# A change to a kernel

A Trainium2 kernel in raw Bass. Each change is traced through the code before it is run; then its result is given, and at the end why.

## The inputs

From the reference program:

~~~python
D_MODEL = 2048
BATCH = 1
SEQ = 256
DEPTH = 2
FFN_HIDDEN = ((8 * D_MODEL + 3 * 256 - 1) // (3 * 256)) * 256
SC_WIDTH = D_MODEL // 2
SC_KERNEL = 3
DN_HEADS = 8
DN_HEAD_DIM = 128
DN_WIDTH = DN_HEADS * DN_HEAD_DIM
DN_CONV = 4
DN_CHUNK = 64
HY_WIDTHS = [SC_WIDTH, SC_WIDTH, SC_WIDTH, 3 * DN_WIDTH, DN_WIDTH, DN_HEADS, DN_HEADS]
HY_COLS = sum(HY_WIDTHS)
NSA_HEADS = 16
NSA_KV_HEADS = 4
NSA_HEAD_DIM = 128
NSA_KV_WIDTH = NSA_KV_HEADS * NSA_HEAD_DIM
CMP_BLOCK = 32
CMP_STRIDE = 16
CMP_HIDDEN = 2 * NSA_HEAD_DIM
SEL_BLOCK = 64
N_SELECT = 16
WINDOW = 512
SEL_Q_BLOCK = 16
WIN_Q_BLOCK = 128
NSA_WIDTHS = [NSA_HEADS * NSA_HEAD_DIM] + [NSA_KV_WIDTH] * 6 + [3 * NSA_HEADS]
NSA_COLS = sum(NSA_WIDTHS)
ATTN_SCALE = NSA_HEAD_DIM ** -0.5
ROPE_THETA = 10000.0
LN_EPS = 1e-5
NORM_EPS = 1e-6
NEG_INF = -1e30
DEEPNORM_ALPHA = (2 * DEPTH) ** 0.25
DEEPNORM_BETA = (8 * DEPTH) ** -0.25
N_EVEN = (DEPTH + 1) // 2
N_ODD = DEPTH // 2
~~~

The reference program's inputs, by name, type and shape:

~~~text
x: float32 [1, 256, 2048]
positions: int32 [1, 256]
ln_mix_g: float32 [2, 2048]
ln_mix_b: float32 [2, 2048]
ln_ffn_g: float32 [2, 2048]
ln_ffn_b: float32 [2, 2048]
ffn_w_in: float32 [2, 2048, 11264]
ffn_w_out: float32 [2, 5632, 2048]
hy_w_in: float32 [1, 2048, 7184]
sc_conv_w: float32 [1, 3, 1024]
dn_conv_w: float32 [1, 4, 3072]
dn_a_log: float32 [1, 8]
dn_dt_bias: float32 [1, 8]
dn_norm_w: float32 [1, 128]
hy_w_out: float32 [1, 2048, 2048]
nsa_w_in: float32 [1, 2048, 5168]
cmp_pos_k: float32 [1, 32, 128]
cmp_w1_k: float32 [1, 4096, 256]
cmp_w2_k: float32 [1, 256, 128]
cmp_pos_v: float32 [1, 32, 128]
cmp_w1_v: float32 [1, 4096, 256]
cmp_w2_v: float32 [1, 256, 128]
nsa_w_out: float32 [1, 2048, 2048]
~~~

## The kernel

This version passes the check below. Parts that the changes do not touch are left out, as marked.

~~~python
from contextlib import ExitStack
import numpy as np
import concourse.bass as bass
from concourse import mybir
F32 = mybir.dt.float32
F32R = mybir.dt.float32r
I32 = mybir.dt.int32
ALU = mybir.AluOpType
ACT = mybir.ActivationFunctionType
AX = mybir.AxisListType
ds = bass.ds
P = 128
D = 2048
KT = D // P
SEQ = 256
NT = SEQ // P
# ... lines 17 to 19 left out
CH = 512
# ... lines 21 to 28 left out
NCG = NCMP * NG
CMPH = 2 * DH
# ... lines 31 to 35 left out
TWO_PI_2 = float(np.float32(2 * np.pi - 6.28125))
TWO_PI_3 = float(2 * np.pi - 6.28125 - TWO_PI_2)
# ... lines 38 to 44 left out
class Plan:
    def __init__(self):
        self.slab, self.chunk = {}, {}
        s = c = 0
        for name, slabs, chunks in (
            ("z0", 4, 1), ("ba", 1, 1), ("z1", 4, 1), ("qkv", 24, 6), ("sc", 24, 6), ("out0", 16, 0),
            ("ffn0", 88, 22), ("fout0", FT, 0),
            ("kc", 4, 1), ("gates", 1, 1), ("vc", 4, 1), ("w1", 8, 2), ("kv", 16, 4), ("q", 16, 4), ("out1", 16, 0),
            ("ffn1", 88, 22), ("fout1", FT, 0),
        ):
            self.slab[name], self.chunk[name] = s, c
            s, c = s + slabs, c + chunks
# ... lines 57 to 63 stand in the diff
    with ctx:
        def sem(name):
            return ctx.enter_context(nc.semaphore(name))
        place = [16512]
        def sb(name, shape, dt=F32, offset=None):
            size = 4 * int(np.prod(shape[1:]))
            if offset is None:
                offset = place[0]
# ... lines 72 to 77 left out
        xt_hi = sb("xt_hi", [P, KT, SEQ], F32R)
        xt_lo = sb("xt_lo", [P, KT, SEQ], F32R)
# ... lines 80 to 84 left out
        yt = sb("yt", [P, KT, SEQ])
# ... lines 86 to 132 left out
        yt_flat = yt[:, :, :].rearrange("p a t -> p (a t)")
# ... lines 134 to 170 left out
        blk_lo = [sb(f"blk_lo{b}", [P, blk_w], F32R, offset=blk_at[b] + 4 * D) for b in range(2)]
        bank = [ctx.enter_context(nc.psum_tensor(f"bank{n}", [P, 512], F32)) for n in range(8)]
        def pair(c):
            return bank[2 * (c % 2)], bank[2 * (c % 2) + 1]
        slab_in = [sem(f"slab_in{n}") for n in range(RAW_SLOTS)]
        w_hi_ready, w_lo_ready = sem("w_hi_ready"), sem("w_lo_ready")
        half_used = sem("half_used")
        a_hi_ready, a_lo_ready = sem("a_hi_ready"), sem("a_lo_ready")
# ... lines 179 to 185 stand in the diff
        var_ready, std_ready, nmr_ready, x_normed = sem("var_ready"), sem("std_ready"), sem("nmr_ready"), sem("x_normed")
        xt_hi_ready, xt_lo_ready = sem("xt_hi_ready"), sem("xt_lo_ready")
        stage_free, silu_done = sem("stage_free"), sem("silu_done")
        hid_ready = sem("hid_ready")
        first_whole = sem("first_whole")
        ident_ready, out_ready = sem("ident_ready"), sem("out_ready")
        for_act, for_pe, from_act, gb_free = sem("for_act"), sem("for_pe"), sem("from_act"), sem("gb_free")
        block = ctx.enter_context(nc.Block())
        def pair(c):
            return bank[2 * (c % 2)], bank[2 * (c % 2) + 1]
        K, n_uses = {}, 0
        def uses(names):
            nonlocal n_uses
# ... lines 199 to 205 stand in the diff
        uses([("ktok", hh) for hh in range(2)] + [("vtok", t, hh) for t in range(NT) for hh in range(2)])
        for t, hh in units:
            uses([("row", t, hh), ("beta", t, hh), ("kk", t, hh), ("kq", t, hh)])
        uses([("eT", t, hh) for t, hh in units])
        for n in range(1, len(BLOCKS)):
            uses([("g", t, n, hh) for t, hh in units])
            for t, hh in units:
                uses([("x", t, n, hh)] + [("t", t, n, hh)] * (n < len(BLOCKS) - 1))
        for t in range(NT):
            if t:
                for hh in range(2):
                    uses([("ks", hh), ("qs", hh)])
            uses([("v", t, hh) for hh in range(2)])
            for hh in range(2):
                uses([("o", t, hh)] + [("s", hh)] * (t == 0))
            uses([("y", t, hh) for hh in range(2)])
        uses([("xT", 1, u) for u in range(8)])
        uses([("ffn", 0, n) for n in range(2 * FFN // CH)])
        uses([("xT", 2, u) for u in range(8)])
        uses([("gates",), ("kh",), ("kcmp",), ("kcmpT",), ("vh",), ("vcmp",)])
        uses([("kv", b, a) for b in range(2) for a in range(2)])
        for g in range(NG):
            uses([("q", 2 * g + a) for a in range(2)])
            for t in range(NT):
                uses([("c", g, t)] + [("s", g, t, b, k) for b in range(2) for k in range(t + 1)])
                uses([("cT", g, t)] + [("pT", g, t, b, k) for b in range(2) for k in range(t + 1)])
                uses([("co", g, t)] + [("po", g, t, b) for b in range(2)] + [("oT", g, t)])
        uses([("xT", 3, u) for u in range(8)])
        uses([("ffn", 1, n) for n in range(2 * FFN // CH)])
        def sp_bank(name):
            return bank[4 + K[name] % 4]
        def wait_sp(eng, name, i=None, per=0):
            eng.wait_ge(sp_ready[K[name] % 4], at(K[name] // 4 + 1, i, per // 4))
        def wait_sp_read(eng, name):
            eng.wait_ge(sp_free[K[name] % 4], K[name] // 4 + 1)
        chunk_end = {}
        for name, m in (("ba", 0), ("z0", 1), ("z1", 1), ("qkv", 6), ("sc", 6), ("ffn0", 22), ("gates", 0), ("kc", 1), ("vc", 1), ("w1", 2),
                        ("kv", 4), ("q", 4), ("ffn1", 22)):
            for n in range(m or 1):
                chunk_end[C[name] + n] = 2 * S[name] + (8 * (n + 1) if m else 2)
# ... lines 246 to 259 left out
        def _(sp):
            def slab(s, src, view, i=None, per=0):
                if s >= RAW_SLOTS:
                    sp.wait_ge(w_lo_ready, at(2 * (s - RAW_SLOTS) + 2, i, 2 * per))
                sp.dma_start(view(raw[:, s % RAW_SLOTS, :]), src).then_inc(slab_in[s % RAW_SLOTS], 16)
            def as_in(v):
                return v.rearrange("p (k n) -> p k n", k=4)
            def cols(w, quad, col):
                return w[quad * 512:(quad + 1) * 512, col].rearrange("(k p) n -> p k n", p=P)
            def small(name, w):
                lo = w.shape[-1] - P
                slab(S[name], w[:, lo:lo + P].rearrange("(k p) n -> p k n", p=P),
                     lambda v: v.rearrange("p (k n) -> p k n", k=KT))
            def chunk(s, w, col, i=None, per=0):
                for quad in range(4):
                    slab(s + quad, cols(w, quad, col), as_in, i, per)
            def outer(name, w, n):
                with sp.Fori(0, n // 4) as i:
                    for j in range(4):
                        slab(S[name] + j, w[ds(i * 512 + j * P, P), :], lambda v: v, i, 4)
            def ffn(name, layer):
                w = ffn_w_in[layer]
                for j in range(2):
                    chunk(S[name] + 4 * j, w, slice(j * FFN, j * FFN + CH))
                with sp.Fori(0, 5) as i:
# ... lines 285 to 297 stand in the diff
            for j in range(2):
                for n, lo in enumerate((SC, 2 * SC, 0)):
                    chunk(S["sc"] + 12 * j + 4 * n, w, slice(lo + j * CH, lo + (j + 1) * CH))
            outer("out0", hy_w_out[0], KT)
            ffn("ffn0", 0)
            if stop != "l0":
                w = nsa_w_in[0]
                for b, name in enumerate(("kc", "vc")):
                    chunk(S[name], w, slice(2048 + b * CH, 2048 + (b + 1) * CH))
                    if b == 0:
                        small("gates", w)
                for b, w1 in enumerate((cmp_w1_k, cmp_w1_v)):
                    for q in range(4):
                        slab(S["w1"] + 4 * b + q, w1[0][q * 1024:(q + 1) * 1024, :].rearrange("(l p) n -> p l n", p=P),
                             lambda v: v.rearrange("p (l n) -> p l n", l=8))
                for n in range(4):
                    chunk(S["kv"] + 4 * n, w, slice(3072 + n * CH, 3072 + (n + 1) * CH))
                for j in range(4):
                    chunk(S["q"] + 4 * j, w, slice(j * CH, (j + 1) * CH))
                outer("out1", nsa_w_out[0], KT)
                ffn("ffn1", 1)
            for n in range(2 * NT):
                sp.wait_ge(out_ready, n + 1)
                rows, col = slice(n // 2 * P, (n // 2 + 1) * P), slice(n % 2 * D // 2, (n % 2 + 1) * D // 2)
                sp.dma_start(out[0, rows, col], x[:, n // 2, col]).then_inc(out_done, 16)
            sp.wait_ge(out_done, 16 * 2 * NT)
        @block.gpsimd
        def _(pool):
# ... lines 326 to 336 left out
            pool.affine_select(out=ident[:, :], in_=ident[:, :], pattern=[[-1, P]], compare_op=ALU.not_equal, fill=1.0,
                               base=0, channel_multiplier=1).then_inc(ident_ready, 1)
# ... lines 339 to 349 left out
            pool.memset(half_pi[:, :], float(np.pi / 2)).then_inc(consts, 1)
            pool.dma_start(misc_w[:, 0:96], dn_conv_w).then_inc(small_in, 16)
            pool.dma_start(misc_w[:, 96:120], sc_conv_w).then_inc(small_in, 16)
            pool.dma_start(norm_w, bcast(dn_norm_w[0], DH)).then_inc(small_in, 16)
            pool.dma_start(misc_w[:, 120:128], bcast(dn_a_log[0], DNH)).then_inc(small_in, 16)
            pool.dma_start(misc_w[:, 128:136], bcast(dn_dt_bias[0], DNH)).then_inc(small_in, 16)
            def layer_norm(n, g, b):
# ... lines 357 to 359 left out
                for a, v in enumerate((g, b)):
                    pool.dma_start(gb[:, a, :], bcast(v, D)).then_inc(gb_in, 16)
                pool.dma_start(lnT[:, :, :], ln_by_feature[:, n, :, :]).then_inc(gb_in, 16)
                pool.wait_ge(gb_in, 48 * (n + 1))
                last = 2 * DEPTH - 1 if stop != "l0" else 1
                if n < last:
                    for bk in range(4):
                        wait_sp(pool, ("xT", n + 1, 4 + bk))
# ... lines 368 to 373 left out
            if stop != "l0":
# ... lines 375 to 380 left out
                for t in range(NT):
                    pool.dma_start(misc_w[:, 64 + t:65 + t].bitcast(I32), positions[0][t * P:(t + 1) * P].rearrange("(p a) -> p a", a=1)).then_inc(nsa_in, 16)
                pool.dma_start(misc_w[0:NCG, 66:67].bitcast(I32), end_positions).then_inc(nsa_in, 16)
                pool.dma_start(misc_w[:, 0:64], bcast(inv_freq, DH // 2)).then_inc(nsa_in, 16)
                for b, p in enumerate((cmp_pos_k, cmp_pos_v)):
                    pool.dma_start(posT[:, b, :], p).then_inc(nsa_in, 16)
            layer_norm(1, ln_ffn_g[0], ln_ffn_b[0])
            if stop != "l0":
                for b, w in enumerate((cmp_w2_k, cmp_w2_v)):
                    pool.dma_start(w2[:, b, :, :], w[0].rearrange("(k p) n -> p k n", p=P)).then_inc(w2_in, 16)
                layer_norm(2, ln_mix_g[1], ln_mix_b[1])
                layer_norm(3, ln_ffn_g[1], ln_ffn_b[1])
        total_slabs = S["kc"] if stop == "l0" else S["fout1"] + FT
        LEAD = 3
# ... lines 395 to 397 left out
        def outer_src(name):
            return hT if name[0] == "f" else qT if name == "out1" else yt
        @block.scalar
        def _(act):
            h_next = [0]
            def halves(count, i=None, per=0):
                for _ in range(count):
                    h = h_next[0]
                    if h >= 2 * total_slabs:
                        return
                    src, slot = half_of(h)
                    if h % 2 == 0:
                        act.wait_ge(slab_in[h // 2 % RAW_SLOTS], at(16 * (h // 2 // RAW_SLOTS + 1), i, 2 * per))
                    if h >= HL_SLOTS:
                        act.wait_ge(half_used, at(h - HL_SLOTS + 1, i, per))
                    act.activation(w_hi[:, slot, :], src, ACT.Copy).then_inc(w_hi_ready, 1)
                    h_next[0] += 1
            def loop_over(n, per_halves, body):
                with act.Fori(0, n) as i:
                    body(i)
                h_next[0] += (n - 1) * per_halves
            def chunk_in(c, i=None, per=0):
                act.wait_ge(half_used, at(chunk_end[c], i, 16 * per))
# ... lines 421 to 433 stand in the diff
                    if q < LEAD - 1:
                        halves(1)
            def outer(name, n):
                src = outer_src(name)
                def split(kt, i=None):
                    act.wait_ge(half_used, at(2 * (S[name] + kt) - 6, i, 8))
                    col = kt if i is None else ds(i * 4 + kt, 1)
                    s_ = src[:, col, :]
                    act.activation(a_hi[:, kt % 4, :], s_, ACT.Copy).then_inc(a_hi_ready, 1)
                def quad(kt, i=None):
# ... lines 444 to 448 left out
                loop_over(n // 4 - 1, 8, lambda i: quad(0, i))
                quad(n - 4)
# ... lines 451 to 466 left out
            def ffn(layer):
                c0, k0 = C[f"ffn{layer}"], K[("ffn", layer, 0)]
                n_sg = layer * (FFN // CH)
# ... lines 470 to 476 left out
                def put_hT(k, f, i=None):
                    for a in range(2):
                        act.wait_ge(sp_ready[(k + a) % 4], at((k + a) // 4 + 1, i, 1))
                        col = slice(f + 2 * a, f + 2 * a + 2) if i is None else ds(i * 8 + f + 2 * a, 2)
                        dst = hT[:, col, :]
                        act.activation(dst, bank[4 + (k + a) % 4][:, :].rearrange("p (a t) -> p a t", a=2),
                                       ACT.Copy).then_inc(sp_free[(k + a) % 4], 1)
# ... lines 484 to 489 left out
                        gate(c0 + 2 + 2 * n, 1 + n, i)
                        put_hT(k0 + 2 * n, 4 * n, i)
                        halves(8, i, 32)
                loop_over(5, 32, body)
                put_hT(k0 + 20, 40)
                for a in range(2):
                    act.wait_ge(sp_free[(k0 + 20 + a) % 4], (k0 + 20 + a) // 4 + 1)
# ... lines 497 to 510 stand in the diff
                c = C[f"z{j}"]
                b = chunk_in(c)
                for t in range(NT):
                    ins = act.activation(z_tok[:, t, 4 * j:4 * j + 4, :], b[t][:, :].rearrange("p (h d) -> p h d", h=4), ACT.Silu)
                ins.then_inc(pair_free[c % 2], 1)
            def qkv_turn(i):
                for j in range(2):
# ... lines 518 to 521 left out
                    for n in range(2):
                        ins = act.activation(conv_in[:, j, 2 * n:2 * n + 2, :],
                                             b[n][:, :].rearrange("p (f t) -> p f t", f=2), ACT.Copy)
# ... lines 525 to 533 left out
            def norm(u):
# ... lines 535 to 537 left out
                act.activation(norm_q, sp_bank(("norm", u))[:, :].rearrange("p (h d) -> p h d", h=4),
                               ACT.Sqrt, bias=eps_nm[:, :]).then_inc(sp_free[K[("norm", u)] % 4], 1)
            act.wait_ge(consts, 3)
            soft, expA = sm[:, 9, :], misc_w[:, 120:128]
            for j in range(2):
                for n in range(3):
# ... lines 544 to 563 left out
                    if n == 0:
# ... lines 565 to 567 left out
                        for a in range(2):
                            ins = act.activation(conv_in[:, j, 2 * a:2 * a + 2, :],
                                                 b[a][:, :].rearrange("p (f t) -> p f t", f=2), ACT.Copy)
# ... lines 571 to 576 left out
            wait_sp_read(act, ("ba",))
            done(act.activation(sm[:, 2, :].rearrange("p (t h) -> p t h", t=NT), sm[:, 0:2, 0:8], ACT.Sigmoid))
            def put(name, dst, n=512):
                wait_sp(act, name)
                act.activation(dst, sp_bank(name)[:, 0:n].rearrange("p (h d) -> p h d", h=4), ACT.Copy)\
                   .then_inc(sp_free[K[name] % 4], 1)
# ... lines 583 to 595 left out
            for t in range(NT):
# ... lines 597 to 603 left out
                for hh in range(2):
                    put(("y", t, hh), yt[:, 8 + 4 * hh:12 + 4 * hh, t * P:(t + 1) * P])
# ... lines 606 to 609 left out
            split_xt(1)
# ... lines 611 to 614 left out
            def rotary_tables():
                act.wait_ge(for_act, 15)
                for r, n in ((slice(0, P), slice(0, 2)), (slice(0, NCG), slice(2, 3))):
# ... lines 618 to 623 left out
            split_xt(2)
            for n, kv in enumerate(("kc", "vc")):
                if n:
                    halves(2)
                    c = C["gates"]
                    act.activation(gates_out, chunk_in(c)[0][:, 0:SEQ], ACT.Copy).then_inc(pair_free[c % 2], 1)
                halves(8)
                if n:
                    wait_sp(act, ("gates",))
                    act.activation(gates, last_cols(("gates",), 3 * NH), ACT.Sigmoid).then_inc(sp_free[K[("gates",)] % 4], 1)
                c = C[kv]
                b = chunk_in(c)
                for a in range(2):
                    ins = act.activation(kcT[:, n, 2 * a:2 * a + 2, :], b[a][:, :].rearrange("p (f t) -> p f t", f=2), ACT.Copy)
# ... lines 638 to 640 left out
            def put_hT(name):
                wait_sp(act, name)
                act.activation(cmp_hT[:, :, 0:NCG], sp_bank(name)[:, 0:128].rearrange("p (k n) -> p k n", k=2)[:, :, 0:NCG],
                               ACT.Copy).then_inc(sp_free[K[name] % 4], 1)
# ... lines 645 to 655 left out
            def rope_stage(c):
                b = chunk_in(c)
                act.wait_ge(for_act, n_for[0])
                for t in range(NT):
                    ins = act.activation(rope_in[:, t, :], b[t][:, :], ACT.Copy)
                ins.then_inc(pair_free[c % 2], 1)
                n_for[0] += 1
            for n in range(4):
# ... lines 664 to 670 left out
                if n == 1:
                    name = ("vcmp",)
                    wait_sp(act, name)
                    act.activation(vcmp[0:NCMP], sp_bank(name)[0:NCMP, :].rearrange("p (g d) -> p g d", g=NG), ACT.Copy)\
                       .then_inc(sp_free[K[name] % 4], 1)
                c = C["kv"] + n
                if n % 2 == 0:
                    rope_stage(c)
                    continue
                b = chunk_in(c)
                for t in range(NT):
                    ins = act.activation(vs[:, n // 2, t, :], b[t][:, :], ACT.Copy)
# ... lines 683 to 700 left out
            def probs_T(g, t):
                name = ("cT", g, t)
                wait_sp(act, name)
                act.activation(pT_cmp[0:NCMP], sp_bank(name)[0:NCMP, :], ACT.Copy).then_inc(sp_free[K[name] % 4], 1)
                for b in range(2):
                    for k in range(t + 1):
                        name = ("pT", g, t, b, k)
                        wait_sp(act, name)
                        act.activation(pT_buf[b][:, k, :], sp_bank(name)[:, :], ACT.Copy).then_inc(sp_free[K[name] % 4], 1)
# ... lines 710 to 735 left out
            split_xt(3)
# ... lines 737 to 739 left out
        def _(dv):
# ... lines 741 to 750 left out
            def mark():
                marks[0] += 1
                return dv.memset(sm[:, 0, marks[0] % 16:marks[0] % 16 + 1], 0.0)
# ... lines 754 to 757 left out
            def halves(count, i=None, per=0):
                for _ in range(count):
                    h = h_next[0]
                    if h >= 2 * total_slabs:
                        return
                    src, slot = half_of(h)
                    dv.wait_ge(w_hi_ready, at(h + 1, i, per))
                    dv.tensor_tensor(w_lo[:, slot, :], src, w_hi[:, slot, :].bitcast(F32), ALU.subtract)\
                      .then_inc(w_lo_ready, 1)
                    h_next[0] += 1
# ... lines 768 to 773 left out
                h_next[0] += (n - 1) * per_halves
            def chunk_in(c, i=None, per=0):
                dv.wait_ge(half_used, at(chunk_end[c], i, 16 * per))
                return pair(c)
            def chunk_staged(c, i=None, per=0):
                dv.wait_ge(pair_free[c % 2], at(c // 2 + 1, i, per))
            def bc(ap, n):
                return ap.unsqueeze(1).to_broadcast([ap.shape[0], n, ap.shape[-1]])
# ... lines 782 to 798 stand in the diff
                        for a in range(2):
                            kt = 2 * u + a
                            src = sp_bank(name)[:, a * SEQ:(a + 1) * SEQ]
                            ins = dv.tensor_scalar(yt[:, kt, :], src, lnT[:, 0, kt:kt + 1], lnT[:, 1, kt:kt + 1],
                                                   ALU.mult, ALU.add)
                        ins.then_inc(sp_free[K[name] % 4], 1)
                    if q < LEAD:
                        halves(1)
                    dv.wait_ge(xt_hi_ready, 4 * m + q + 1)
                    v = slice(4 * q, 4 * q + 4)
                    dv.tensor_tensor(xt_lo[:, v, :], yt[:, v, :], xt_hi[:, v, :].bitcast(F32), ALU.subtract)\
                      .then_inc(xt_lo_ready, 1)
            def outer(name, n):
                src = outer_src(name)
                def split(kt, i=None):
# ... lines 814 to 816 left out
                    dv.tensor_tensor(a_lo[:, kt % 4, :], s_, a_hi[:, kt % 4, :].bitcast(F32), ALU.subtract)\
                      .then_inc(a_lo_ready, 1)
                def quad(kt, i=None):
# ... lines 820 to 824 left out
                loop_over(n // 4 - 1, 8, lambda i: quad(0, i))
                quad(n - 4)
            def ln(n, last=False):
# ... lines 828 to 830 left out
                else:
                    dv.wait_ge(x_in_sem, 16 * NT)
                def add(t):
                    for c in range(4):
                        v = x[:, t, c * CH:(c + 1) * CH]
                        ins = dv.scalar_tensor_tensor(v, v, ALPHA, bank[4 * t + c][:, :], ALU.mult, ALU.add)
                    own(ins)
                def moments(t):
                    for c in range(4):
                        ins = dv.bn_stats(stats[:, t, c, :], x[:, t, c * CH:(c + 1) * CH])
# ... lines 841 to 848 left out
                def result(t):
                    for c in range(2):
                        v, w = x[:, t, c * D // 2:(c + 1) * D // 2], slice(c * D // 2, (c + 1) * D // 2)
                        own(dv.scalar_tensor_tensor(v, v, mv[:, t, 0:1], gb[:, 0, w], ALU.subtract, ALU.mult))
# ... lines 853 to 856 left out
                dv.wait_ge(half_used, 2 * (S[name] + (FT if n % 2 else KT)))
# ... lines 858 to 860 left out
                if last:
                    dv.wait_ge(gb_in, 48 * (n + 1))
# ... lines 863 to 866 left out
            def ffn(layer):
                c0, k0 = C[f"ffn{layer}"], K[("ffn", layer, 0)]
                n_hid = layer * (FFN // CH)
# ... lines 870 to 876 left out
                        ins = dv.tensor_tensor(hid[:, t, :], b[t][:, :], sg[:, t, :], ALU.mult)
                        ins.then_inc(hid_ready if t else pair_free[c % 2], 1)
                halves(16)
                up(c0 + 1, k0, True)
                def body(i):
                    for n in range(2):
                        halves(16, i, 32)
                        up(c0 + 3 + 2 * n, k0 + 2 + 2 * n, False, i)
# ... lines 885 to 895 stand in the diff
                    for f in range(4):
                        wv = w(f, taps - 1 - tap)
                        if tap == 0:
                            ins = dv.tensor_scalar(dst[:, f, :], src[:, f, :], wv, None, ALU.mult)
                        else:
                            ins = dv.scalar_tensor_tensor(dst[:, f, tap:], src[:, f, 0:SEQ - tap], wv, dst[:, f, tap:],
                                                          ALU.mult, ALU.add)
                    if tap < taps - 1:
# ... lines 904 to 931 left out
            for j in range(2):
# ... lines 933 to 948 left out
                else:
                    wait_sp_read(dv, ("ba",))
# ... lines 951 to 959 left out
                for a in range(2):
                    v = conv_out[:, 2 * a:2 * a + 2, :].rearrange("p f t -> p (f t)")
                    ins = dv.tensor_tensor(yt[:, 4 * j + 2 * a:4 * j + 2 * a + 2, :].rearrange("p f t -> p (f t)"), v, b[a][:, :], ALU.mult)
# ... lines 963 to 965 left out
            b = sp_bank(name)
# ... lines 967 to 969 left out
            dv.tensor_tensor(kdec, b[:, 16:24], gc_[:, 0:8], ALU.subtract).then_inc(sp_free[K[name] % 4], 1)
            dv.wait_ge(sp_free[K[name] % 4], K[name] // 4 + 1)
# ... lines 972 to 983 left out
            def sp_out(ins, name):
                ins.then_inc(sp_free[K[name] % 4], 1)
            def sp4(name):
                return sp_bank(name)[:, :].rearrange("p (h d) -> p h d", h=4)
            def heads_of(t, hh):
                return slice(8 * t + 4 * hh, 8 * t + 4 * hh + 4)
# ... lines 990 to 993 left out
            for t, hh in units:
# ... lines 995 to 1012 left out
                to_pe(dv.tensor_tensor(X, bc(ident[:, :], 4), E, ALU.subtract), ("m", t, 0, hh))
            for t, hh in units:
# ... lines 1015 to 1017 left out
                sp_out(dv.tensor_tensor(T, bc(ident[:, :], 4), sp4(name), ALU.subtract), name)
                to_pe(dv.tensor_tensor(E, AT, bc(blk_mask[:, 1, :], 4), ALU.mult), ("m", t, 1, hh))
            for n in range(1, len(BLOCKS)):
                for t, hh in units:
                    Dt, AT, E, T, X, G = tiles_of(t, hh)
                    wait_sp(dv, ("x", t, n, hh))
                    if n < len(BLOCKS) - 1:
                        wait_sp(dv, ("t", t, n, hh))
                        sp_out(dv.tensor_tensor(X, X, sp4(("x", t, n, hh)), ALU.subtract), ("x", t, n, hh))
                        sp_out(dv.tensor_tensor(T, T, sp4(("t", t, n, hh)), ALU.subtract), ("t", t, n, hh))
                        to_pe(dv.tensor_tensor(E, AT, bc(blk_mask[:, n + 1, :], 4), ALU.mult), ("m", t, n + 1, hh))
                    else:
                        sp_out(dv.tensor_tensor(X, X, sp4(("x", t, n, hh)), ALU.subtract), ("x", t, n, hh))
            for t in range(NT):
                heads = [heads_of(t, hh) for hh in range(2)]
                tiles = [tiles_of(t, hh) for hh in range(2)]
                for hh in range(2):
                    Dt, AT, E, T, X, G = tiles[hh]
                    ins = dv.tensor_tensor(T, v_tok[:, t, 4 * hh:4 * hh + 4, :], over(beta[:, heads[hh]], DH), ALU.mult)
                    if t == 0:
                        to_pe(ins, ("rhs", t, hh))
                        continue
# ... lines 1040 to 1049 left out
                    to_pe(mark(), ("rhs", t, hh))
# ... lines 1051 to 1074 left out
            mark().then_inc(gb_free, 1)
            outer("out0", KT)
            ln(0)
            split_xt(1)
            mark().then_inc(gb_free, 1)
# ... lines 1080 to 1083 left out
            split_xt(2)
            halves(3)
            dv.wait_ge(nsa_in, 16 * 6)
            rows = [(slice(0, P), slice(0, 2)), (slice(0, NCG), slice(2, 3))]
            for r, n in rows:
# ... lines 1089 to 1092 left out
                own(dv.tensor_scalar(tv, av, float(1 / (2 * np.pi)), ROUND, ALU.mult, ALU.add))
                own(dv.tensor_scalar(tv, tv, ROUND, None, ALU.subtract))
# ... lines 1095 to 1102 left out
            def block_sum(b):
                chunk_staged(C["vc" if b else "kc"])
                for hf in range(2):
                    lo = slice(16 * hf, 16 * hf + 16)
# ... lines 1107 to 1112 left out
            def block_lo(b):
                dv.tensor_tensor(blk_lo[b][:, 0:blk_n], yt_flat[:, 0:blk_n], blk_hi[b][:, 0:blk_n].bitcast(F32), ALU.subtract)\
# ... lines 1115 to 1138 left out
            kb = sp_bank(name)
            rows_ = slice(0, NCG)
# ... lines 1141 to 1158 left out
            def put_T(k, dst):
                for a in range(2):
                    dv.wait_ge(sp_ready[(k + a) % 4], (k + a) // 4 + 1)
                    dv.tensor_copy(dst(a), bank[4 + (k + a) % 4][:, :].rearrange("p (h t) -> p h t", h=2)).then_inc(sp_free[(k + a) % 4], 1)
            for b in range(2):
                halves(8)
                if b == 0:
                    name = ("kcmpT",)
                    wait_sp(dv, name)
                    sp_out(dv.tensor_copy(kcmpT[:, 0:NCG], sp_bank(name)[:, 0:NCG]), name)
                rope(C["kv"] + 2 * b)
                halves(8)
                put_T(K[("kv", b, 0)], lambda a: ksT[:, b, 2 * a:2 * a + 2, :])
# ... lines 1172 to 1176 left out
            def scores(g, t):
# ... lines 1178 to 1182 left out
                v = sp_bank(name)[:, 0:HPG * NCMP].rearrange("p (h n) -> p h n", h=HPG)
# ... lines 1184 to 1186 left out
                for b in range(2):
                    v = sc_buf[b][:, 0:HPG * kn].rearrange("p (h n) -> p h n", h=HPG)
                    hp = HPG // (t + 1)
                    for k in range(t + 1):
# ... lines 1191 to 1193 left out
                        sp_out(dv.scalar_tensor_tensor(v[:, hp * k:hp * k + hp, :], sp_bank(name)[:, :].rearrange("p (h n) -> p h n", h=hp),
# ... lines 1195 to 1208 left out
            def branches(g, t):
# ... lines 1210 to 1221 left out
                mark().then_inc(for_pe, 1)
            halves(8)
            rope(C["q"])
            for g in range(NG):
                n = 1 if g < NG - 1 else 0
                halves(n)
                put_T(K[("q", 2 * g)], lambda a: qT[:, 4 * g + 2 * a:4 * g + 2 * a + 2, :])
# ... lines 1229 to 1244 left out
            mark().then_inc(gb_free, 1)
            outer("out1", KT)
            ln(2)
            split_xt(3)
            mark().then_inc(gb_free, 1)
# ... lines 1250 to 1252 left out
        def _(pe):
            n_pe = [0]
            def sp_use(name, i=None, per=0):
                k = K[name]
                if k >= 4:
                    pe.wait_ge(sp_free[k % 4], at(k // 4, i, per // 4))
                return bank[4 + k % 4]
            def sp_done(ins, name):
                ins.then_inc(sp_ready[K[name] % 4], 1)
            def handed(name):
                pe.wait_ge(for_pe, FP[name])
            def used(ins, h=None):
                ins.then_inc(half_used, 1)
            def passes(dst, l_hi, l_lo, r_hi, r_lo, start, stop, shared=False):
                pe.matmul(dst, l_hi, r_hi, start=start, stop=False, skip_group_check=shared)
# ... lines 1268 to 1278 stand in the diff
                    for a in range(2):
                        for t in range(NT):
                            ins = pe.transpose(b[:, a * SEQ + t * P:a * SEQ + (t + 1) * P],
                                               x[:, t, (2 * u + a) * P:(2 * u + a + 1) * P], ident[:, :])
                    sp_done(ins, name)
            def slab_in_chunk(s, quad, b, by_token, i, per, m, after):
                if m is not None:
                    pe.wait_ge(xt_lo_ready, 4 * m + quad + 1)
                for hf in range(2):
                    h = 2 * (s + quad) + hf
                    pe.wait_ge(w_lo_ready, at(h + 1, i, 2 * per))
                    for kk in range(2):
                        kt = 4 * quad + 2 * hf + kk
                        cols = slice(kk * CH, (kk + 1) * CH)
                        hi, lo = w_hi[:, h % HL_SLOTS, cols], w_lo[:, h % HL_SLOTS, cols]
                        if by_token:
                            for t in range(NT):
                                v = slice(t * P, (t + 1) * P)
                                ins = passes(b[t][:, :], xt_hi[:, kt, v], xt_lo[:, kt, v], hi, lo, kt == 0, kt == KT - 1)
                        else:
                            for f in range(4):
                                v = slice(f * P, (f + 1) * P)
                                ins = passes(b[f // 2][:, f % 2 * SEQ:(f % 2 + 1) * SEQ], hi[:, v], lo[:, v],
                                             xt_hi[:, kt, :], xt_lo[:, kt, :], kt == 0 and f % 2 == 0, kt == KT - 1, True)
                    used(ins)
                    if 2 * quad + hf + 1 in (after or {}):
                        after[2 * quad + hf + 1]()
            def chunk(s, c, by_token, i=None, per=0, between=None, m=None, after=None):
                if c >= 2:
                    pe.wait_ge(pair_free[c % 2], at(c // 2, i, per // 2))
                b = pair(c)
                if between:
                    after = {2: between}
                for quad in range(4):
                    slab_in_chunk(s, quad, b, by_token, i, 4 * per, m, after)
            def small(s, c):
                if c >= 2:
                    pe.wait_ge(pair_free[c % 2], c // 2)
                b = pair(c)[0]
                for hf in range(2):
                    h = 2 * s + hf
                    pe.wait_ge(w_lo_ready, h + 1)
                    for kk in range(KT // 2):
                        kt = hf * (KT // 2) + kk
                        cols = slice(kk * P, (kk + 1) * P)
                        ins = passes(b[:, 0:SEQ], w_hi[:, h % HL_SLOTS, cols], w_lo[:, h % HL_SLOTS, cols],
                                     xt_hi[:, kt, :], xt_lo[:, kt, :], kt == 0, kt == KT - 1)
                    used(ins)
# ... lines 1327 to 1332 left out
            def outer(name, n, layer):
                for b in range(4):
                    last = max(k for k in ks_before[name] if k % 4 == b)
                    pe.wait_ge(sp_free[b], last // 4 + 1)
# ... lines 1337 to 1339 left out
                def tile(kt, tokens, i=None):
                    pe.wait_ge(a_lo_ready, at(A0[name] + kt + 1, i, 4))
                    for hf in range(2):
                        h = 2 * (S[name] + kt) + hf
                        pe.wait_ge(w_lo_ready, at(h + 1, i, 8))
                        for cc in range(2):
                            cols = slice(cc * CH, (cc + 1) * CH)
                            for t in tokens:
                                v = slice(t * P, (t + 1) * P)
                                ins = passes(bank[4 * t + 2 * hf + cc][:, :], a_hi[:, kt % 4, v], a_lo[:, kt % 4, v],
                                             w_hi[:, h % HL_SLOTS, cols], w_lo[:, h % HL_SLOTS, cols],
# ... lines 1351 to 1366 left out
            def ffn(layer):
                s0, c0 = S[f"ffn{layer}"], C[f"ffn{layer}"]
                n_hid = layer * (FFN // CH)
# ... lines 1370 to 1379 left out
                for n in range(2):
                    chunk(s0 + 4 * n, c0 + n, True, m=None if n else 2 * layer + 1)
                with pe.Fori(0, 5) as i:
                    for n in range(2):
                        chunk(s0 + 8 + 8 * n, c0 + 2 + 2 * n, True, i, 4, lambda: hidden_T(n, n_hid + n + 1, i))
                        chunk(s0 + 12 + 8 * n, c0 + 3 + 2 * n, True, i, 4)
                hidden_T(10, n_hid + 11)
                outer(f"fout{layer}", FT, layer)
# ... lines 1388 to 1395 stand in the diff
                for j in range(2):
                    chunk(S["qkv"] + 4 * j, C["qkv"] + j, False, i, 2)
            def squares_sum(u):
                pe.wait_ge(act_done, u + 1)
                name = ("norm", u)
                b = sp_use(name)
                sp_done(pe.matmul(b[:, :], ones[:, :], norm_sq.rearrange("p h d -> p (h d)"), start=True, stop=True), name)
            def decays():
# ... lines 1404 to 1407 left out
            for n in range(6):
# ... lines 1409 to 1414 left out
                chunk(S["sc"] + 4 * n, C["sc"] + n, False, after=after)
# ... lines 1416 to 1434 left out
            for t, hh in units:
                v = slice(t * P, (t + 1) * P)
# ... lines 1437 to 1457 left out
            for t in range(NT):
                v = slice(t * P, (t + 1) * P)
# ... lines 1460 to 1479 left out
            xT(1)
# ... lines 1481 to 1483 left out
            xT(2)
            chunk(S["kc"], C["kc"], False, m=2)
            small(S["gates"], C["gates"])
            chunk(S["vc"], C["vc"], False, between=lambda: small_T("gates", C["gates"], gates_out))
# ... lines 1488 to 1494 left out
            def keys_cmp():
                name = ("kcmp",)
                pe.wait_ge(w2_in, 16 * 2)
# ... lines 1498 to 1518 left out
            for b_ in range(2):
# ... lines 1520 to 1524 left out
                for q in range(8):
                    h = 2 * (S["w1"] + 4 * b_) + q
                    pe.wait_ge(w_lo_ready, h + 1)
                    for ll in range(4):
                        l = 4 * q + ll
                        cols, v = slice(ll * CMPH, (ll + 1) * CMPH), slice(l * NCG, l * NCG + P)
                        ins = passes(b[:, 0:CMPH], blk_hi[b_][:, v], blk_lo[b_][:, v], w_hi[:, h % HL_SLOTS, cols],
                                     w_lo[:, h % HL_SLOTS, cols], l == 0, l == CMPB - 1)
# ... lines 1533 to 1557 left out
            for b_ in range(2):
                chunk(S["kv"] + 8 * b_, C["kv"] + 2 * b_, True, between=None if b_ else first)
                chunk(S["kv"] + 8 * b_ + 4, C["kv"] + 2 * b_ + 1, True, between=second)
            chunk(S["q"], C["q"], True)
            n_fa = 16
            def scores(g, t):
                v = slice(t * P, (t + 1) * P)
# ... lines 1565 to 1615 left out
            for g in range(NG):
# ... lines 1617 to 1625 left out
                if g < NG - 1:
                    chunk(S["q"] + 4 * (g + 1), C["q"] + g + 1, True, after=stages)
# ... lines 1628 to 1632 left out
            xT(3)
            ffn(1)
_INS = ['x', 'positions', 'ln_mix_g', 'ln_mix_b', 'ln_ffn_g', 'ln_ffn_b', 'ffn_w_in', 'ffn_w_out',
        'hy_w_in', 'sc_conv_w', 'dn_conv_w', 'dn_a_log', 'dn_dt_bias', 'dn_norm_w', 'hy_w_out',
        'nsa_w_in', 'cmp_pos_k', 'cmp_w1_k', 'cmp_w2_k', 'cmp_pos_v', 'cmp_w1_v', 'cmp_w2_v', 'nsa_w_out']
def kernel(**inputs):
# ... lines 1639 to 1642 left out
    def give(name, a):
        a = np.ascontiguousarray(a)
        arrays[name] = a
        args.append(nc.dram_tensor(name, a.shape, mybir.dt.from_np(a.dtype), kind="ExternalInput").ap())
    def by_feature(a):
        a = np.asarray(a)
        return a.reshape(a.shape[0], -1, P).transpose(2, 1, 0)
    laid = dict(inputs)
    for name in ("sc_conv_w", "dn_conv_w"):
        laid[name] = by_feature(inputs[name][0]).reshape(P, -1)
    for name in ("cmp_pos_k", "cmp_pos_v"):
        laid[name] = np.asarray(inputs[name])[0].T
    for name in _INS:
        give(f"in_{name}_dram", laid[name])
    half = DH // 2
    give("inv_freq_dram", np.power(np.float32(10000.0), -np.arange(half, dtype=np.float32) / half).astype(np.float32))
# ... lines 1659 to 1664 stand in the diff
    return r.results[0]["out_dram"]
~~~

## The check

Each version is built for the chip and then run in the instruction-level simulator with its race detector on. The run must end, and the outputs must be finite and agree with the reference within bounds. A version can fail by a data race, a semaphore race, a deadlock, NaN or inf, wrong values, a read of memory that it has not written, or a refusal by the build. The simulator fills memory that was never written with NaN and refuses most reads of bytes that still belong to an earlier tile. The race detector takes semaphore waits and drains, with what follows from them, as order. Queue order serves between TensorE's matmuls and transposes, except in the row-tile case below; on another engine it does not order a compute instruction's write after an earlier compute instruction's read, whatever the distance. It also counts as data races, when nothing orders them, two engines on one PSUM bank and 32-partition quadrant, reads included; two matmuls from different row tiles of one tiling mode into one bank and quadrant; and two Pool instructions in which different Q7 cores both read or both write the same 16 partitions, the cores being counted from each operand's start partition. A wait on an engine's compute instruction covers its earlier compute instructions. Most reads of SBUF or PSUM bytes last written under another tensor's name are refused, padding included.

## Change 1, to the kernel above

~~~diff
--- before.py
+++ after.py
@@ -57,7 +57,7 @@
 def trunk(nc, x_in, positions, ln_mix_g, ln_mix_b, ln_ffn_g, ln_ffn_b, ffn_w_in, ffn_w_out,
           hy_w_in, sc_conv_w, dn_conv_w, dn_a_log, dn_dt_bias, dn_norm_w, hy_w_out,
           nsa_w_in, cmp_pos_k, cmp_w1_k, cmp_w2_k, cmp_pos_v, cmp_w1_v, cmp_w2_v, nsa_w_out,
-          inv_freq, ln_by_feature, end_positions, out, stop=None):
+          inv_freq, ln_by_feature, end_positions, x_by_feature, out, stop=None):
     plan = Plan()
     S, C = plan.slab, plan.chunk
     ctx = ExitStack()
@@ -179,7 +179,7 @@
         pair_free = [sem(f"pair_free{n}") for n in range(2)]
         sp_ready = [sem(f"sp_ready{n}") for n in range(4)]
         sp_free = [sem(f"sp_free{n}") for n in range(4)]
-        x_in_sem, small_in, nsa_in, w2_in = sem("x_in_sem"), sem("small_in"), sem("nsa_in"), sem("w2_in")
+        x_in_sem, xt_in, small_in, nsa_in, w2_in = sem("x_in_sem"), sem("xt_in"), sem("small_in"), sem("nsa_in"), sem("w2_in")
         gb_in, out_done = sem("gb_in"), sem("out_done")
         consts, pool_chain, x_scaled = sem("consts"), sem("pool_chain"), sem("x_scaled")
         dve, act_done = sem("dve"), sem("act_done")
@@ -199,7 +199,6 @@
             for name in names:
                 K[name] = n_uses
                 n_uses += 1
-        uses([("xT", 0, u) for u in range(8)])
         uses([("ba",)])
         uses([("norm", u) for u in range(8)])
         uses([("gc",)])
@@ -285,13 +284,15 @@
                     for n in range(4):
                         chunk(S[name] + 8 + 4 * n, w, ds(i * 2 * CH + (n // 2 + 1) * CH + (n % 2) * FFN, CH), i, 16)
                 outer("fout" + name[-1], ffn_w_out[layer], FT)
+            w = hy_w_in[0]
+            for quad in range(4):
+                v = slice(4 * quad, 4 * quad + 4)
+                sp.dma_start(yt[:, v, :], x_by_feature[:, v, :]).then_inc(xt_in, 16)
+                slab(S["z0"] + quad, cols(w, quad, slice(6144, 6144 + CH)), as_in)
+            small("ba", w)
+            chunk(S["z1"], w, slice(6144 + CH, 6144 + 2 * CH))
             for t in range(NT):
                 sp.dma_start(x[:, t, :], x_in[0, t * P:(t + 1) * P, :]).then_inc(x_in_sem, 16)
-            w = hy_w_in[0]
-            for j in range(2):
-                chunk(S[f"z{j}"], w, slice(6144 + j * CH, 6144 + (j + 1) * CH))
-                if j == 0:
-                    small("ba", w)
             with sp.Fori(0, 3) as i:
                 for j in range(2):
                     chunk(S["qkv"] + 4 * j, w, ds(i * 2 * CH + 3 * SC + j * CH, CH), i, 8)
@@ -421,13 +422,6 @@
                 return pair(c)
             def split_xt(m):
                 for q in range(4):
-                    if m == 0:
-                        for u in (2 * q, 2 * q + 1):
-                            wait_sp(act, ("xT", m, u))
-                            ins = act.activation(xt_hi[:, 2 * u:2 * u + 2, :], sp_bank(("xT", m, u))[:, :].rearrange("p (a t) -> p a t", a=2),
-                                                 ACT.Copy)
-                        ins.then_inc(xt_hi_ready, 1)
-                        continue
                     for u in (2 * q, 2 * q + 1):
                         wait_sp_read(act, ("xT", m, u))
                     act.activation(xt_hi[:, 4 * q:4 * q + 4, :], yt[:, 4 * q:4 * q + 4, :], ACT.Copy).then_inc(xt_hi_ready, 1)
@@ -497,14 +491,16 @@
                 outer(f"fout{layer}", FT)
             def last_cols(name, n):
                 return sp_bank(name)[:, 0:SEQ].rearrange("p (t m) -> p t m", t=NT)[:, :, P - n:]
-            halves(LEAD)
-            split_xt(0)
+            for q in range(4):
+                act.wait_ge(xt_in, 16 * (q + 1))
+                act.activation(xt_hi[:, 4 * q:4 * q + 4, :], yt[:, 4 * q:4 * q + 4, :], ACT.Copy).then_inc(xt_hi_ready, 1)
+                halves(2)
             for j in range(2):
                 if j:
                     halves(2)
                     c = C["ba"]
                     act.activation(ba_out, chunk_in(c)[0][:, 0:SEQ], ACT.Copy).then_inc(pair_free[c % 2], 1)
-                halves(8)
+                halves(8 if j else LEAD)
                 if j:
                     wait_sp(act, ("ba",))
                     act.activation(sm[:, 0:NT, :], last_cols(("ba",), 2 * DNH), ACT.Copy).then_inc(sp_free[K[("ba",)] % 4], 1)
@@ -782,17 +778,8 @@
             def over(ap, n):
                 return ap.unsqueeze(2).to_broadcast([ap.shape[0], ap.shape[1], n])
             def split_xt(m):
-                if m:
-                    dv.wait_ge(gb_in, 48 * m)
+                dv.wait_ge(gb_in, 48 * m)
                 for q in range(4):
-                    if m == 0:
-                        dv.wait_ge(xt_hi_ready, q + 1)
-                        for u in (2 * q, 2 * q + 1):
-                            v = slice(2 * u, 2 * u + 2)
-                            dv.tensor_tensor(xt_lo[:, v, :], sp_bank(("xT", m, u))[:, :].rearrange("p (a t) -> p a t", a=2),
-                                             xt_hi[:, v, :].bitcast(F32), ALU.subtract).then_inc(sp_free[K[("xT", m, u)] % 4], 1)
-                        mark().then_inc(xt_lo_ready, 1)
-                        continue
                     for u in (2 * q, 2 * q + 1):
                         name = ("xT", m, u)
                         wait_sp(dv, name)
@@ -885,11 +872,13 @@
                 loop_over(5, 32, body)
                 outer(f"fout{layer}", FT)
             dv.memset(sm[:, 15, :], 0.0).then_inc(stage_free, 2)
-            halves(LEAD)
-            split_xt(0)
+            for q in range(4):
+                v = slice(4 * q, 4 * q + 4)
+                dv.wait_ge(xt_hi_ready, q + 1)
+                dv.tensor_tensor(xt_lo[:, v, :], yt[:, v, :], xt_hi[:, v, :].bitcast(F32), ALU.subtract).then_inc(xt_lo_ready, 1)
+                halves(2)
             dv.wait_ge(consts, 3)
-            halves(2)
-            halves(8 * 2)
+            halves(LEAD + 8 + 2)
             dv.wait_ge(small_in, 16 * 5)
             def conv(dst, src, w, taps, i=None, per=0, per_halves=0):
                 for tap in range(taps):
@@ -1268,11 +1257,8 @@
                 pe.matmul(dst, l_hi, r_lo, start=False, stop=False, skip_group_check=shared)
                 return pe.matmul(dst, l_lo, r_hi, start=False, stop=stop, skip_group_check=shared)
             def xT(m):
-                if m == 0:
-                    pe.wait_ge(ident_ready, 1)
-                    pe.wait_ge(x_in_sem, 16 * NT)
                 for u in range(8):
-                    if m and u % 2 == 0:
+                    if u % 2 == 0:
                         pe.wait_ge(x_normed, 5 * (m - 1) + 2 + u // 2)
                     name = ("xT", m, u)
                     b = sp_use(name)
@@ -1388,8 +1374,8 @@
             order = {"out0": ("y", 1, 1), "fout0": ("ffn", 0, 21), "out1": ("oT", NG - 1, NT - 1), "fout1": ("ffn", 1, 21)}
             ks_before = {n: range(K[last] + 1) for n, last in order.items()}
             chunks_before = {"out0": C["ffn0"], "fout0": C["kc"], "out1": C["ffn1"], "fout1": C["fout1"]}
-            xT(0)
             chunk(S["z0"], C["z0"], True, m=0)
+            pe.wait_ge(ident_ready, 1)
             small(S["ba"], C["ba"])
             chunk(S["z1"], C["z1"], True, between=lambda: small_T("ba", C["ba"], ba_out))
             with pe.Fori(0, 3) as i:
@@ -1659,6 +1645,7 @@
     norms = [(inputs[f"ln_{k}_g"][i], inputs[f"ln_{k}_b"][i]) for i in range(DEPTH) for k in ("mix", "ffn")]
     give("ln_by_feature_dram", np.stack([np.stack([np.asarray(v).reshape(KT, P).T for v in n], 1) for n in norms], 1))
     give("end_positions_dram", np.tile(np.asarray(inputs["positions"])[0, CMPB - 1::STRIDE], NG).reshape(NCG, 1))
+    give("x_by_feature_dram", by_feature(np.asarray(inputs["x"])[0]))
     args.append(nc.dram_tensor("out_dram", (1, SEQ, D), F32, kind="ExternalOutput").ap())
     trunk(nc, *args, stop=STOP)
     r = run(nc, [arrays], core_ids=[0])
~~~

### Trace

1. The diff, hunk by hunk.
 - `trunk` gains the argument `x_by_feature`.
 - A semaphore `xt_in` is added.
 - `uses([("xT", 0, u) ...])` is removed, so every later K falls by 8.
 - SP: four DMAs fill `yt[:, 4q:4q+4, :]`, each `then_inc(xt_in, 16)`, each followed by a z0 slab. Then come ba, z1 and the `x` loads.
 - ACT `split_xt` loses its m == 0 arm.
 - ACT prologue: `wait_ge(xt_in, 16 * (q + 1))`, copy yt to xt_hi, `halves(2)`, then `halves(8 if j else LEAD)`.
 - DVE `split_xt` loses its m == 0 arm and always waits `gb_in`.
 - DVE prologue: xt_lo = yt - xt_hi, `halves(2)`, then `halves(LEAD + 8 + 2)`.
 - PE: `xT` loses the m == 0 waits, `xT(0)` goes, and the `ident_ready` wait moves after chunk z0.
 - Host: `give("x_by_feature_dram", ...)`.

2. Does the new input have the right shape and position? `by_feature(x[0])` takes [256, 2048] to (256, 16, 128), then transpose(2, 1, 0) gives [128, 16, 256]. Entry [p, kt, t] is x[t, kt*128 + p], which is what the removed PE transposes produced. It is given after `end_positions_dram` and before out, matching the signature. Each DMA is F32 to F32, [128, 4, 256] on both sides, SBUF destination, partitions in dim 0, so it is legal from SP.

3. Do the K shifts break bank rotation? 8 is two whole turns of four banks, so K % 4 is unchanged for every name and K // 4 falls by 2. The removed xT(0) uses gave exactly two ready and two free increments per bank. `("ba",)` becomes K = 0, bank 4, and `sp_use` rightly takes no wait for k < 4. `ks_before` is computed from K. The counts agree.

4. Do the halves totals agree? ACT before: LEAD + 8 + 2 + 8 = 21 with LEAD = 3. After: 4*2 + 3 + 2 + 8 = 21. DVE before: 3 + 2 + 16 = 21. After: 8 + (3 + 8 + 2) = 21. On ACT, the j = 1 branch still starts at h = 11 in both versions.

5. Can the new interleaving deadlock? Trip q = 0: SP issues yt part 0 and slab 0. ACT copies, increments xt_hi_ready to 1, then makes h = 0, 1. DVE waits xt_hi_ready 1, increments xt_lo_ready to 1, then w_lo_ready to 2. PE quad 0 needs xt_lo_ready 1 and w_lo_ready 1, 2. Trip q = 3 makes h = 6, 7. If HL_SLOTS were as small as 4, h = 7 would need half_used 4, which quads 0 and 1 give with xt_lo_ready 2. Next, LEAD reaches h = 10, before the z0 drain, as in the former order. RAW_SLOTS is not printed, but SP's wait for slab s needs only halves of slab s - RAW_SLOTS, whose yt part has already been issued. No cycle appears.

6. Which waits leave with the removed blocks? PE's `x_in_sem` wait guarded the transposes of x, which are gone. The printed first reader of x is DVE in `ln(0)`, which has `dv.wait_ge(x_in_sem, 16 * NT)`, the full count. `ident_ready` is taken before `small`, hence before `small_T` transposes with ident. xt_lo_ready still gets four increments; only the marks go, and their column index is taken modulo 16 so it stays in range. The DVE `gb_in` wait was already active for m = 1, 2, 3.

7. Is later reuse of yt ordered? DVE writes yt in the sc products, after waits on half_used of sc chunks. Those follow PE matmuls that waited on xt_lo_ready, which follow DVE's reads of yt, which follow ACT's via xt_hi_ready. The first access to yt is the DMA write, so nothing unwritten is read once the wait really covers it.

8. Does `act.wait_ge(xt_in, 16 * (q + 1))` cover DMA q? SP issues yt part 0, slab 0, yt part 1, slab 1 and so on. For slabs 0 and 1, `if s >= RAW_SLOTS` takes no wait with any slot count above 1. Even a taken wait would concern w_lo_ready of an earlier slab. Nothing in SP waits on xt_in. DMAs 0 and 1 (1 MiB / 2 = 512 KiB each, 128 partitions, k = 16) can therefore be in flight together on one semaphore.

9. Run that by hand. DMA 0 posts +1 from each of 16 SDMA engines as each engine finishes; DMA 1 does the same. If engine 15 lags on DMA 0 while engine 0 has already finished both, then 15 increments of DMA 0 plus 1 of DMA 1 make 16. ACT's wait for 16 passes while one engine's partitions of yt part 0 are still unwritten. The Trainium skill's DMA page describes exactly this: two DMAs in flight sharing a semaphore let a wait for 16·(k+1) pass before DMA k has fully landed, and completion is not FIFO per issuing engine. Trip q = 1 (32) has the same defect with DMAs 2 and 3. Trip q = 3 (64) is the total, and is sound.

10. Could another line close it? DMA 1 would have to be issued after ACT's wait of 16 was met, or after SP itself had waited for DMA 0's 16. Between them SP has only slab 0, which for s = 0 carries no wait. The other printed DMA semaphores behave differently: `slab_in` has one semaphore per slot, reused only after w_lo_ready. `x_in_sem` is waited at 16*NT, `small_in` at 16*5, `nsa_in` at 16*6 and `w2_in` at 32, all totals. Pool waits for `gb_in` 48*(n+1) before the next three. None of them has a partial wait with a later DMA in flight, so xt_in is the first of its kind here and the passing version is no evidence for it.

11. Under which heading would it be met? The value 16 can be reached by increments of DMA 0 or of DMA 1: a wait that different increments can meet. The consequent unordered read of yt against DMA 0's write is a data race following from the same fault. The ambiguous wait comes first, since at trip 0 ACT meets the wait before it reads yt.

12. Weighing: layout, K shift, halves counts, ident, x and deadlock checks close. The partial waits on xt_in have no line that closes them, and they are present on the first ACT instructions. The forecast is a semaphore race on `xt_in`; a data race on yt is second. The remaining chance of a pass lies in the detector treating DMAs of one issuing queue as completing in order.

Verdict before the run: it fails with a semaphore race (chance of passing: 14 in 100).

### Result

The version failed with a semaphore race.

~~~text
SemaphoreRace: Activation (I-1014) waits for semaphore $120 xt_in >= 16, which can be met by SP (I-83) (incremented it to 16) and also by SP (I-89) (incremented it to 64): on hardware the wait may pass after either.
~~~

## Trying a fix

Step 9 of the trace found this: the wait for `xt_in >= 16` on I-1014 is ACT's trip q = 0. SP's I-83 is the first `yt` DMA, and I-89, counted to 64, is the fourth. Each DMA in flight needs its own semaphore.

~~~diff
--- before.py
+++ after.py
@@ -180,5 +180,6 @@
         sp_ready = [sem(f"sp_ready{n}") for n in range(4)]
         sp_free = [sem(f"sp_free{n}") for n in range(4)]
-        x_in_sem, xt_in, small_in, nsa_in, w2_in = sem("x_in_sem"), sem("xt_in"), sem("small_in"), sem("nsa_in"), sem("w2_in")
+        x_in_sem, small_in, nsa_in, w2_in = sem("x_in_sem"), sem("small_in"), sem("nsa_in"), sem("w2_in")
+        xt_in = [sem(f"xt_in{q}") for q in range(4)]
         gb_in, out_done = sem("gb_in"), sem("out_done")
         consts, pool_chain, x_scaled = sem("consts"), sem("pool_chain"), sem("x_scaled")
@@ -288,5 +289,5 @@
             for quad in range(4):
                 v = slice(4 * quad, 4 * quad + 4)
-                sp.dma_start(yt[:, v, :], x_by_feature[:, v, :]).then_inc(xt_in, 16)
+                sp.dma_start(yt[:, v, :], x_by_feature[:, v, :]).then_inc(xt_in[quad], 16)
                 slab(S["z0"] + quad, cols(w, quad, slice(6144, 6144 + CH)), as_in)
             small("ba", w)
@@ -493,5 +494,5 @@
                 return sp_bank(name)[:, 0:SEQ].rearrange("p (t m) -> p t m", t=NT)[:, :, P - n:]
             for q in range(4):
-                act.wait_ge(xt_in, 16 * (q + 1))
+                act.wait_ge(xt_in[q], 16)
                 act.activation(xt_hi[:, 4 * q:4 * q + 4, :], yt[:, 4 * q:4 * q + 4, :], ACT.Copy).then_inc(xt_hi_ready, 1)
                 halves(2)
~~~

Each of the four semaphores now gets 16 from one DMA only, so ACT's wait in trip q covers part q of `yt`, and DVE's read follows through `xt_hi_ready`. Three more semaphores are needed, likely well within 256 on the core, of which some are reserved. Bank turns and the 21 halves still agree. The remaining risk is a second fault that the first hid, such as a left-out line that uses `x` or shares the bytes of `yt`. Chance of passing: 85 in 100.

The patched version passed the check.

The pass confirms that one semaphore per load removes the ambiguity; the patched version was not run on a chip. The patch cures the fault, adds no order between the loads and gives up only three more semaphores. That these fit "likely well within 256" was a guess at left-out lines, and the build bears it out. "Each DMA in flight needs its own semaphore" is too wide: loads that share one are sound under a full-total wait, as `x_in_sem` at `16 * NT` is.

## Why change 1 failed

The deciding rule is in the Trainium skill's DMA page: with two DMAs in flight on one semaphore, a wait for 16·(k+1) can pass before DMA k has landed. Before the change, PE waited for the full total, `pe.wait_ge(x_in_sem, 16 * NT)`, and ACT read the transposed banks only after PE. A chip could be harmed: ACT, and DVE after it, could read parts of `yt` not yet written. The page reports such stale reads on trn2.

The trace in hindsight. The forecast was right, and for the real cause: steps 8 and 9 decided it.

Step 8 says rightly that a taken slab wait would concern `w_lo_ready` of an earlier slab, and that nothing in SP waits on `xt_in`. It does not follow that such a wait gives no order. DVE makes those halves only after `xt_hi_ready`, which follows ACT's wait on `xt_in`, so a taken wait would hold later `yt` loads behind an earlier trip. The conclusion stands because slab 0 takes no wait. Step 9 works out 16 and 32 and leaves out 48, which is exposed too, to the fourth load.

Step 5 set `HL_SLOTS` to 4 as a guess, and `RAW_SLOTS` is unprinted. Step 7 rests on left-out calls before the products into `yt`. The patched version keeps the layout, the K shift, the halves counts and the moved `ident_ready` wait, so its pass bears out the conclusions of steps 2 to 7 in the simulator. The data race on `yt` that step 11 named second goes with the repair.

To carry over. When several DMAs share one semaphore and a wait takes a partial count, check each DMA that the wait does not count. Its increment must be ordered after the wait, or after the increments that the wait counts. Where neither holds, wait for the full total, or give the part that is waited for alone its own semaphore.
